# A change to a kernel

A Trainium2 kernel in raw Bass. Each change is traced through the code before it is run; then its result is given, and at the end why.

## The inputs

From the reference program:

~~~python
D_MODEL = 1024
BATCH = 1
SEQ = 256
DEPTH = 2
DEC_BATCH = 8
DEC_SEQ = 4
PAST_LEN = 2048
PAGE_SIZE = 128
A_WIDTH = D_MODEL
A_GROUPS = 8
A_GROUP_DIM = A_WIDTH // A_GROUPS
A_CHUNK = 128
R_HEADS = 4
R_QK_DIM = D_MODEL // R_HEADS
R_V_DIM = 2 * R_QK_DIM
R_QK_WIDTH = R_HEADS * R_QK_DIM
R_V_WIDTH = R_HEADS * R_V_DIM
R_CHUNK = 128
ROPE_BASE = 10000.0
IN_COLS = 2 * A_WIDTH + 2 * R_QK_WIDTH + 2 * R_V_WIDTH + 2 * D_MODEL
N_GROUPS = 4
EXPERTS_PER_GROUP = 8
N_EXPERTS = N_GROUPS * EXPERTS_PER_GROUP
TOP_K = 2
EXPERT_DIM = 256
EPS = 1e-6
kernel_name = "hybrid_gmlp_retention_hmoe_decode_step"
_drawn_inputs = setup_inputs
def setup_inputs(seed: int = 0) -> dict:
    key = jax.random.key(seed)
    ks = jax.random.split(key, 24)
    nrm = jax.random.normal
    D = D_MODEL
    f32 = jnp.float32
    return {
        "x_prompt": nrm(ks[0], (BATCH, SEQ, D), f32),
        "x_sample": nrm(ks[1], (DEC_BATCH, DEC_SEQ, D), f32),
        "state_ret": 0.05 * nrm(ks[2], (DEPTH, DEC_BATCH, R_HEADS, R_QK_DIM, R_V_DIM), f32),
        "c_prompt": nrm(ks[3], (BATCH, D), f32),
        "c_sample": nrm(ks[4], (DEC_BATCH, D), f32),
        "w_mod": 0.5 * D ** -0.5 * nrm(ks[5], (DEPTH, D, 6 * D), f32),
        "b_mod": 0.02 * nrm(ks[6], (DEPTH, 6 * D), f32),
        "norm1_g": 1.0 + 0.02 * nrm(ks[7], (DEPTH, D), f32),
        "w_in": D ** -0.5 * nrm(ks[8], (DEPTH, D, IN_COLS), f32),
        "ln_v_g": 1.0 + 0.02 * nrm(ks[9], (DEPTH, A_WIDTH), f32),
        "ln_v_b": 0.02 * nrm(ks[10], (DEPTH, A_WIDTH), f32),
        "w_s": A_CHUNK ** -0.5 * nrm(ks[11], (DEPTH, A_GROUPS, A_CHUNK, A_CHUNK), f32),
        "b_s": 1.0 + 0.02 * nrm(ks[12], (DEPTH, A_GROUPS, A_CHUNK), f32),
        "w_a_out": A_WIDTH ** -0.5 * nrm(ks[13], (DEPTH, A_WIDTH, D), f32),
        "w_b_out": R_V_WIDTH ** -0.5 * nrm(ks[14], (DEPTH, R_V_WIDTH, D), f32),
        "w_o": D ** -0.5 * nrm(ks[15], (DEPTH, D, D), f32),
        "norm2_g": 1.0 + 0.02 * nrm(ks[16], (DEPTH, D), f32),
        "w_router_group": D ** -0.5 * nrm(ks[17], (DEPTH, D, N_GROUPS), f32),
        "b_router_group": 0.01 * nrm(ks[18], (DEPTH, N_GROUPS), f32),
        "w_router_expert": D ** -0.5 * nrm(ks[19], (DEPTH, D, N_EXPERTS), f32),
        "b_router_expert": 0.01 * nrm(ks[20], (DEPTH, N_EXPERTS), f32),
        "w_gate": D ** -0.5 * nrm(ks[21], (DEPTH, N_EXPERTS, D, EXPERT_DIM), f32),
        "w_up": D ** -0.5 * nrm(ks[22], (DEPTH, N_EXPERTS, D, EXPERT_DIM), f32),
        "w_down": EXPERT_DIM ** -0.5 * nrm(ks[23], (DEPTH, N_EXPERTS, EXPERT_DIM, D), f32),
        "final_g": 1.0 + 0.02 * nrm(jax.random.fold_in(key, 99), (D,), f32),
    }
def setup_inputs(seed=0):
    import zlib
    import numpy as np
    out = dict(_drawn_inputs(seed))
    spreads = {}
    factors = {'ln_v_g': 2.761,
     'ln_v_b': 2.86,
     'b_s': 7.474,
     'norm2_g': 3.329,
     'b_router_group': 8.0,
     'b_router_expert': 6.963,
     'final_g': 2.856}
    for name, (base, spread) in spreads.items():
        noise = np.random.default_rng([zlib.crc32(name.encode()), seed]).standard_normal(out[name].shape)
        drawn = base * np.exp(spread * noise) if base else spread * noise
        out[name] = __import__('jax').numpy.asarray(drawn.astype(out[name].dtype))
    for name, factor in factors.items():
        out[name] = (out[name] * factor).astype(out[name].dtype)
    return out
~~~

## The kernel

This version passes the check below. Parts that the changes do not touch are left out, as marked.

~~~python
import math
from contextlib import ExitStack
import numpy as np
import concourse.bass as bass
from concourse import mybir
D = 1024
SEQ = 256
DEPTH = 2
NB, NT = 8, 4
NS = NB * NT
TOK = SEQ + NS
PAST = 2048
P = 128
KT = D // P
HEADS, DK, DV = 4, 256, 512
QKW, VW = HEADS * DK, HEADS * DV
GROUPS, PER_GROUP, FE = 4, 8, 256
NE = GROUPS * PER_GROUP
# ... lines 19 to 22 left out
CAP = 64
OCAP = 128
PACK = 2 * TOK
HEAD = TOK + CAP
TAIL = PACK - HEAD
HGW = PACK + OCAP
PAIRS = NE // 2
NOVER = (2 * TOK) // (CAP + 1)
MODS = 12
SLOT_STEPS = (
    [("mod", i) for i in range(MODS)] + [(kind, i) for kind in ("v", "u", "ga", "a", "q", "k") for i in range(2)]
    + [("vr", i) for i in range(4)] + [("gr", i) for i in range(4)] + [("st", i) for i in range(NB)]
    + [("gb", 0), ("gb", 1)] + [("b", i) for i in range(4)] + [("o", 0), ("o", 1)]
)
SLOT_OF = {s: n for n, s in enumerate(SLOT_STEPS)}
TOKEN_SLOTS = len(SLOT_STEPS)
# ... lines 39 to 44 stand in the diff
    gmlp = (
        [("v", 0), ("v", 1), ("u", 0), ("lnfold", 0), ("u", 1), ("lnfold", 1)]
        + [("mix", i) for i in range(4)] + [("mixs", j) for j in range(4)]
        + [("ga", 0), ("ga", 1), ("a", 0), ("a", 1)]
    )
    late = [("mod", (l, i)) for i in (range(4, MODS) if l == 0 else range(AHEAD, 10))]
    columns = [(kind, i) for kind in ("q", "k") for i in range(2)] + [("vr", i) for i in range(4)]
    spread = []
    for n, step in enumerate(columns):
        spread += [step] + late[n:n + 1]
        if n == min(len(late), len(columns) - 1):
            spread += [("fold", "token"), ("scale", 2)]
# ... lines 57 to 72 stand in the diff
LAST_MODS = [[("mod", (1, i)) for i in range(4, AHEAD)], []]
GROUPS_OF_MODS = {
    (0, "start"): [(0, i) for i in range(4)],
    (0, "token"): [(0, i) for i in range(4, MODS)],
# ... lines 77 to 81 left out
FOLD_OF = {m: (l, name, n) for (l, name), group in GROUPS_OF_MODS.items() for n, m in enumerate(group)}
YBANK = 7
def tiles_of(step, l):
    kind, i = step
    if kind in ("v", "vr", "gr"):
        return ["p0", "p1", "s"]
    if kind in ("u", "ga", "a", "q", "k", "gb", "o"):
        return ["c0", "c1", "c2", "c3"]
    if kind == "mod":
        return ["modp"]
    if kind == "b":
        return ["c0", "c1"]
# ... lines 94 to 109 stand in the diff
    return ["t"]
TILES, used = {}, [0] * 8
def use(key, b):
    TILES[key] = (b, used[b])
# ... lines 114 to 121 left out
for _l in range(DEPTH):
    if _l == 0:
        use((0, "ss1"), YBANK)
    for _s in STEPS[_l]:
# ... lines 126 to 132 left out
        if _s[0] == "mod" or _s[0] == "fold" and waiting is not None and FOLD_OF[waiting[1][1]][0:2] == (_l, _s[1]):
# ... lines 134 to 152 left out
        kind, i = _s
# ... lines 154 to 156 left out
        elif _s in SLOT_OF:
# ... lines 158 to 173 left out
for _key in LOADS:
    if _key[1][0] == "st":
# ... lines 176 to 178 left out
def row_of(key):
    l, step = key
    if step[0] == "mod":
        m, i = step[1]
        return m * LAYER_SLOTS + SLOT_OF["mod", i]
    if step[0] == "pair":
        return l * LAYER_SLOTS + TOKEN_SLOTS + 3 * step[1] + step[2]
    return l * LAYER_SLOTS + SLOT_OF[step]
CONSTS = {}
_at = 0
# ... lines 189 to 196 stand in the diff
    CONSTS[_name] = (_at, _width)
    _at += _width
CW = _at
CFIRST = P + ROWS + 1
# ... lines 201 to 203 left out
for _name, _width in [
    ("bmod", 6 * KT), ("g1", KT), ("g2", KT), ("lng", D), ("lnb", D), ("lngs", 2 * P), ("lnbs", 2 * P),
    ("bs", 8 * P), ("wst", 8 * P), ("bss", 8 * NS), ("wss", 2 * NS), ("wr", KT * 36), ("br", 1),
# ... lines 207 to 209 left out
PW = _at
def decay(head):
    return math.log1p(-(2.0 ** (-5 - head)))
def constants():
    f = np.float32
    c = np.zeros((P, CW), f)
    def put(name, value):
        at, width = CONSTS[name]
        c[:, at:at + width] = np.asarray(value, f).reshape(P, width)
    p = np.arange(P)
    put("ident", np.eye(P))
    put("modfold", (p[:, None] % NS == np.arange(ROWS)[None, :]))
    put("tri", p[:, None] < p[None, :])
    put("tri_copies", p[:, None] < p[None, :] % NS)
    put("tri_incl", p[:, None] <= p[None, :])
    put("fold", (p[:, None] % NS == p[None, :] % NS) * 0.25)
    half = DK // 2
    inv_freq = np.power(f(10000.0), -np.arange(half, dtype=f) / f(half)).astype(f)
    pos = np.concatenate([np.arange(SEQ), np.tile(PAST + np.arange(NT), NB)]).astype(f)
    angle = (inv_freq[:, None] * pos[None, :]).astype(f)
    put("cos", np.cos(angle))
    put("sin", np.sin(angle))
    g = np.array([decay(h) for h in range(HEADS)])
# ... lines 233 to 240 stand in the diff
    h, b, s = p // NS, p % NS // NT, p % NT
    same = (h[:, None] == h[None, :]) & (b[:, None] == b[None, :]) & (s[None, :] >= s[:, None])
# ... lines 243 to 248 stand in the diff
    put("iota8", np.broadcast_to(np.arange(8) - 64, (P, 8)))
    e = np.arange(NE)
    put("iota32", np.broadcast_to(e - 576, (P, NE)))
    put("base32", np.broadcast_to(e * CAP, (P, NE)))
# ... lines 253 to 255 left out
    put("novr", np.broadcast_to(np.arange(NOVER), (P, NOVER)))
    put("gurow", np.broadcast_to(TOKEN_SLOTS + e // 2 * 3 + e % 2, (P, NE)))
    put("drow", np.broadcast_to(TOKEN_SLOTS + e // 2 * 3 + 2, (P, NE)))
    put("dhalf", np.broadcast_to(e % 2, (P, NE)))
    return c
QK_AT = 0
MERGED_AT = QK_AT + 2 * KT * TOK
VV_AT = MERGED_AT + KT * TOK
# ... lines 264 to 273 left out
def build(nc, stream, consts, params, x_in, c_in, gfin, y_out, state_out, state_sample_out, v_out):
    f32, i32 = mybir.dt.float32, mybir.dt.int32
    ALU, ACT, AX = mybir.AluOpType, mybir.ActivationFunctionType, mybir.AxisListType
    with ExitStack() as ctx:
        def sb(name, shape, dt=f32):
            return ctx.enter_context(nc.sbuf_tensor(name, shape, dt))
        def sem(name):
            return ctx.enter_context(nc.semaphore(name))
        ring = [sb(f"ring{r}", [P, SLOT]) for r in range(RING)]
        cst = sb("cst", [P, CW])
        prm = sb("prm", [P, PW])
        xT = sb("xT", [P, KT, TOK])
        hT = sb("hT", [P, KT, TOK])
        cT = sb("cT", [P, KT, 32])
        mods = sb("mods", [P, DEPTH, 6 * KT, ROWS])
        bias_next = sb("bias_next", [P, 6 * KT])
        scaled = sb("scaled", [P, KT, ROWS])
        modp = sb("modp", [P, 2, 512])
        ones = sb("ones", [P, P])
        spare = sb("spare", [P, 1])
        work = sb("work", [P, WORK])
        rope = sb("rope", [P, 2, TOK])
        stats = sb("stats", [P, 2, 6])
# ... lines 297 to 304 stand in the diff
        novf = sb("novf", [1, 2])
        novi = sb("novi", [1, 2], i32)
        otab = sb("otab", [1, 4, NOVER], i32)
        offi = sb("offi", [1, NE], i32)
        gfs = sb("gfs", [P, KT])
        ovd = sb("ovd", [P, KT * TOK])
        slotcol = sb("slotcol_now", [P, 1])
        ps = [ctx.enter_context(nc.psum_tensor(f"ps{b}", [P, 512], f32)) for b in range(8)]
        def C(name):
            at, width = CONSTS[name]
            return cst[:, at:at + width]
        def R(name):
            at, width = PARAMS[name]
            return prm[:, at:at + width]
        def cut(ap, *shape):
            if len(shape) == 1:
                return ap
            names = "abc"[:len(shape)]
            return ap.rearrange(f"p ({' '.join(names)}) -> p {' '.join(names)}", **dict(zip(names, shape)))
        def W(at, *shape):
            return cut(work[:, at:at + int(np.prod(shape))], *shape)
        qT = W(QK_AT, KT, TOK)
        kT = W(QK_AT + KT * TOK, KT, TOK)
        bT = W(QK_AT, 2 * KT, TOK)
        merged = W(MERGED_AT, KT, TOK)
        vn = W(VV_AT, 2, D)
        vns = W(VV_AT + 2 * D, 2, P)
        uT = W(VV_AT + 2 * D + 2 * P, KT, TOK)
        vr = W(VV_AT, 2, VW)
        vrs = W(VV_AT + 2 * VW, DV)
        sgb = cut(ovd[:, :], KT, TOK)
        sg = W(SG_AT, 2, VW)
        sgs = W(SG_AT + 2 * VW, DV)
        mixed = W(SG_AT, 512)
# ... lines 339 to 345 stand in the diff
            place[0] += int(np.prod(shape))
            return W(at, *shape)
        xs = [W(0, KT, P)]
        ovw = work[:, KT * P:KT * P + SLOT]
        psel = X(3, PACK)
        htok = X(3, D)
        place[0] = KT * P + SLOT
        square = {1: W(place[0], KT, TOK), 2: W(SG_AT, KT, TOK)}
        hg = X(KT, HGW)
        ot1, ot2 = W(place[0], NOVER, NE), W(place[0] + NOVER * NE, NOVER, NE)
        pick12, above = W(place[0], 2, 3, NE), W(place[0] + NOVER * NE, 3, NE)
        pt = X(2, TOK)
        rows4 = X(4, TOK)
        hid = X(4, 64)
        hidT = X(2 * P)
        yslot = X(D)
        first_xs = cut(yslot, KT, P)
        part = X(TOK)
        diag = cut(prm[:, bs_at:bs_at + 3 * 4 * P], 3 * 4, P)
        over_hid = cut(ovd[:, 2 * D:2 * D + 4 * 64], 4, 64)
        xs.append(W(place[0], KT, P))
# ... lines 367 to 371 left out
        otf, obe, rowoff, vals, packed = X(4, NOVER), X(3, NE), X(NE), X(3, 4), X(2, 3)
        lgs = X(3, P)
        assert place[0] <= WORK
# ... lines 375 to 396 left out
        ln_ready = sem("ln_ready")
        fold_ready = sem("fold_ready")
        v_stored = sem("v_stored")
# ... lines 400 to 406 stand in the diff
        x_ready = sem("x_ready")
        exp_in = sem("exp_in")
        exp_out = sem("exp_out")
# ... lines 410 to 428 left out
        def wait_reads(eng, keys, free=None):
            least = {}
            for key in keys:
                b, u = TILES[key]
                least[b] = max(least.get(b, 0), u + 1)
            if free is not None:
                b, u = TILES[free]
                least[b] = max(least.get(b, 0), u)
            for b, value in least.items():
                if value > 0:
                    eng.wait_ge(acc_free[b], value)
        def wait_free(pe, key, reads=()):
            wait_reads(pe, reads, free=key)
            return ps[bank(key)]
        def wait_made(eng, key):
            b, u = TILES[key]
            eng.wait_ge(acc_ready[b], u + 1)
            return ps[b]
        def made(ins, key):
            ins.then_inc(acc_ready[bank(key)], 1)
        def taken(ins, key):
            ins.then_inc(acc_free[bank(key)], 1)
# ... lines 451 to 454 left out
        def tiles(l, step, names):
            return [(l, step, name) for name in names]
        def mod_of(l):
            return mods[:, l, :, :]
        def row(ap, index):
            return ap[bass.ds(index, 1), :, :].rearrange("o p w -> (o p) w")
        block = ctx.enter_context(nc.Block())
        @block.sync
        def _(sp):
            def load(n):
                sp.dma_start(ring[n % RING][:, :], row(stream, row_of(LOADS[n]))).then_inc(slot_loaded[n % RING], 16)
            def load_half(n, half):
                cols = slice(half * SLOT // 2, (half + 1) * SLOT // 2)
                landed = rest_of_slot if half else slot_loaded
                sp.dma_start(ring[n % RING][:, cols], row(stream, row_of(LOADS[n]))[:, cols]).then_inc(landed[n % RING], 16)
            sp.dma_start(cT[:, :, :], c_in).then_inc(c_loaded, 16)
            sp.dma_start(xT[:, :, :], x_in).then_inc(x_loaded, 16)
            sp.dma_start(prm[:, 0:PFIRST], params[0, :, 0:PFIRST]).then_inc(head_loaded, 16)
# ... lines 473 to 476 left out
            for n in range(RING, len(LOADS)):
                if n == RING + 1:
                    sp.dma_start(cst[:, CFIRST:CW], consts[:, CFIRST:CW]).then_inc(rest_loaded, 16)
                    sp.dma_start(gfs[:, :], gfin).then_inc(rest_loaded, 16)
                    sp.dma_start(prm[:, PFIRST:PW], params[0, :, PFIRST:PW]).then_inc(params_loaded[0], 16)
# ... lines 482 to 499 left out
            sp.wait_ge(rf_stored, 16 * HEADS * DEPTH)
        @block.gpsimd
        def _(pool):
# ... lines 503 to 505 left out
            def inverse_root(l, n):
# ... lines 507 to 512 left out
                pool.tensor_tensor(rstd[:, m:m + 1], rstd[:, m:m + 1], C("half"), ALU.pow).then_inc(rstd_ready, 1)
            for l in range(DEPTH):
                if l > 0:
                    pool.wait_ge(x_ready, (norm_of(l, 1) - 1) * KT + 1)
                    pool.dma_start(prm[:, PFIRST:PW], params[l, :, PFIRST:PW]).then_inc(params_loaded[l], 16)
                pool.wait_ge(params_loaded[l], 16)
                wss = cut(R("wss"), 2, NS)
                mask = C("mixmask").rearrange("p (o t) -> p o t", o=1).broadcast_to([P, 2, NS])
                pool.tensor_tensor(wss, wss, mask, ALU.mult).then_inc(mask_ready, 1)
# ... lines 522 to 525 left out
                for step in STEPS[l]:
# ... lines 527 to 531 left out
                    elif step == ("lnfold", 1):
# ... lines 533 to 535 left out
                        pool.dma_start(row(v_out, l), work[:, VV_AT + 2 * D:VV_AT + 2 * D + 2 * P]).then_inc(v_stored, 16)
                        pool.memset(prm[:, ln_at:ln_at + 2 * D], 0.0).then_inc(qm_zero, 1)
                    elif kind == "st":
                        if i == 0:
                            wait_reads(pool, [(l, ("kts", 0), "t")])
                        for b in range(2) if i == 0 else range(i + 1, min(i + 2, NB)):
                            if b >= 2:
                                wait_made(pool, (l, ("st", b - 2), f"1{HEADS - 1}"))
                            pool.tensor_tensor(kzm[:, b % 2, :], kzs[:, :], C("zetas")[:, b:b + 1].broadcast_to([P, DK]), ALU.mult).then_inc(kzm_ready, 1)
# ... lines 545 to 561 left out
                if l + 1 < DEPTH:
                    pool.dma_start(prm[:, 0:PFIRST], params[l + 1, :, 0:PFIRST]).then_inc(head_next, 16)
                first = pool.value_load(novi[0:1, 0:1], min_val=0, max_val=DEPTH * NOVER)
                number = pool.value_load(novi[0:1, 1:2], min_val=0, max_val=NOVER)
                with pool.If(number > 0):
                    wait_made(pool, (l, ("pair", 0), f"g{KT // 2 - 1}"))
                    with pool.Fori(0, number) as n:
# ... lines 569 to 574 left out
                        pool.dma_start(ovw, row(stream, l * LAYER_SLOTS + gu)).then_inc(over_gu_loaded, 16)
                        pool.wait_ge(over_down_made, o + 1)
                        pool.dma_start(ovd[:, 0:2 * D], halves[bass.ds(l * LAYER_SLOTS + dn, 1), bass.ds(half, 1), :, :].rearrange("s q p w -> (s q p) w")).then_inc(over_down_loaded, 16)
# ... lines 578 to 582 left out
        def _(pe):
            pending = []
            def mm(out, lhsT, rhs, start, stop, **k):
                return nc.tensor.matmul(out, lhsT, rhs, start=start, stop=stop, **k)
# ... lines 587 to 647 left out
            def gather(keys, four, cols, at):
                for k in range(4 * four, 4 * four + 4):
                    out = wait_free(pe, keys[k % 4]) if at == 0 else ps[bank(keys[k % 4])]
# ... lines 651 to 666 left out
            for l in range(DEPTH):
                for step in STEPS[l]:
# ... lines 669 to 721 left out
                    elif kind == "kts":
# ... lines 723 to 727 left out
                        made(last, (l, step, "t"))
                    elif kind == "scs":
                        out = wait_free(pe, (l, step, "t"))
                        for dt in range(2):
                            for h in range(HEADS):
                                last = mm(out[32 * h:32 * h + 32, 0:NS], kT[:, 2 * h + dt, SAMPLES], qT[:, 2 * h + dt, SAMPLES],
                                          dt == 0, dt == 1, skip_group_check=True)
                        made(last, (l, step, "t"))
                    elif kind == "kt":
                        out = wait_free(pe, (l, step, "t"))
                        for c in range(2):
                            for dt in range(2):
                                last = transposed(out[:, (2 * c + dt) * P:(2 * c + dt) * P + P], kT[:, 2 * i + dt, c * P:c * P + P], C("ident"))
                        made(last, (l, step, "t"))
                    elif kind == "sc":
# ... lines 743 to 771 stand in the diff
                            wait_free(pe, (l, "ysample"), [(l, ("scs", 0), "t")] + [(l, ("vr", m), "s") for m in range(4)])
                            mm(out[:, :], scs[:, :], vrs, True, False, skip_group_check=True)
                            pe.wait_ge(qm_ready, l + 1)
                        state = cut(slot(l, step)[:, :], HEADS, 2, DV)
                        def outer(dt):
                            for h in range(HEADS):
                                wait_free(pe, (l, step, f"{dt}{h}"))
                            for h in range(HEADS):
                                key = (l, step, f"{dt}{h}")
                                made(mm(ps[bank(key)][:, :], kzm[32 * h:32 * h + 32, i % 2, dt * P:dt * P + P],
                                        vrs[32 * h:32 * h + 32, :], True, True), key)
                        for dt in range(2):
                            for h in range(HEADS):
                                last = mm(out[32 * h:32 * h + 32, :], qm[:, i, 2 * h + dt, :], state[:, h, dt, :],
                                          False, i == NB - 1 and dt == 1, skip_group_check=True)
                            if i == NB - 1 and dt == 1:
                                made(last, (l, "ysample"))
                            if dt == 0:
                                pe.wait_ge(kzm_ready, l * NB + i + 1)
# ... lines 791 to 812 left out
                    elif kind == "htok":
                        for j in range(5):
                            if j == 1:
                                out = wait_free(pe, (l, step, "lgt"), [(l, ("logits", 0), "lg")])
# ... lines 817 to 848 left out
                    elif kind == "gather":
                        pe.wait_ge(sel_ready, l * 2 + 1)
                        for four in range(2):
# ... lines 852 to 857 left out
                            else:
                                wait_reads(pe, tiles(l, ("htok", 0), [f"h{j}" for j in range(5)]))
# ... lines 860 to 862 left out
                for p in range(PAIRS):
# ... lines 864 to 876 left out
                    if p == 0:
# ... lines 878 to 885 left out
                        with pe.If(number > 0):
                            wait_reads(pe, tiles(l, pair, [f"g{n}" for n in range(KT // 2)] + ["bc0", "bc1", "bc2"]))
                            with pe.Fori(0, number) as n:
# ... lines 889 to 907 left out
                                for ft in range(KT):
# ... lines 909 to 911 left out
                                    mm(out[:, 0:TOK], yslot[:, ft * P:ft * P + P], pt[:, 0, :], True, True).then_inc(over_sum_made, 1)
                            pe.wait_ge(over_sum_taken, (first + number) * KT + 1)
                    if p >= 1:
                        wait_reads(pe, tiles(l, ("pair", p - 1), ("y0", "y1")))
# ... lines 916 to 935 left out
                wait_reads(pe, tiles(l, ("pair", PAIRS - 1), ("y0", "y1")))
# ... lines 937 to 947 left out
        def _(act):
            def apply(out, in_, func, **k):
                return act.activation(out, in_, func, **k)
            def store_state(l, b):
                wait_reads(act, [(l, ("st", b), f"1{HEADS - 1}")])
# ... lines 953 to 960 stand in the diff
                else:
                    act.wait_ge(x_ready, (m - 1) * KT + f + 1)
                apply(square[2 - (m + 1) % 2][:, f, :], xT[:, f, :], ACT.Square).then_inc(square_ready, 1)
            def load_sqrt():
                apply(spare[:, :], C("eps"), ACT.Sqrt)
            def root(key):
                out = wait_made(act, key)
                taken(apply(rms, out[:, 0:TOK], ACT.Sqrt, scale=1.0 / D, bias=C("eps")), key)
            def mod_out(l, step):
                out = wait_made(act, (l, step, "modp"))
                taken(apply(modp[:, MOD_TURN[step[1]] % 2, :], out[:, :], ACT.Copy), (l, step, "modp"))
            def silu_gate(out, dst, experts):
                gate = cut(out, experts, 2, 64)[:, :, 0, :]
                return apply(dst, gate, ACT.Silu)
            def windows(l, p):
                if p == 0:
                    act.wait_ge(offsets_ready, l + 1)
                    wait_reads(act, tiles(l, ("gather", 0), [f"g{k}" for k in range(KT)]))
                if p == 1:
                    wait_reads(act, tiles(l, ("pair", 0), [f"g{k}" for k in range(KT // 2)]))
# ... lines 981 to 986 left out
            apply(cT[:, :, :], cT[:, :, :], ACT.Silu).then_inc(silu_c_ready, 1)
            act.wait_ge(head_loaded, 48)
            load_sqrt()
            for l in range(DEPTH):
                n_var = 3
                for step in STEPS[l]:
# ... lines 993 to 1021 left out
                    elif kind in ("ga", "gb"):
                        dst = merged if kind == "ga" else sgb
                        for c in range(4):
                            out = wait_made(act, (l, step, f"c{c}"))
                            taken(apply(dst[:, 4 * i + c, :], out[:, 0:TOK], ACT.Sigmoid), (l, step, f"c{c}"))
                    elif kind in ("vr", "gr"):
                        if step == ("vr", 0):
                            act.wait_ge(v_stored, l * 16 + 16)
                        dst, dsts, func = (vr, vrs, ACT.Copy) if kind == "vr" else (sg, sgs, ACT.Silu)
                        for tt in range(2):
                            out = wait_made(act, (l, step, f"p{tt}"))
                            heads = cut(dst[:, tt, :], HEADS, DV)[:, :, i * P:i * P + P]
                            taken(apply(heads, cut(out[:, :], HEADS, P), func), (l, step, f"p{tt}"))
                        out = wait_made(act, (l, step, "s"))
                        taken(apply(dsts[:, i * P:i * P + P], out[:, 0:P], func), (l, step, "s"))
                    elif kind == "st" and i >= 1:
                        store_state(l, i - 1)
                    elif kind == "kts":
                        out = wait_made(act, (l, step, "t"))
# ... lines 1041 to 1064 stand in the diff
                        apply(sgs, sgs, ACT.Copy, scale=rstd[:, n_var % 2:n_var % 2 + 1]).then_inc(b_ready, 1)
                        n_var += 1
                    elif kind == "bts":
                        out = wait_made(act, (l, step, "t"))
                        for c in range(4):
                            dst = bT.rearrange("p (h c) t -> p h c t", c=4)[:, :, c, SAMPLES]
                            last = apply(dst, cut(out[:, c * P:c * P + P], HEADS, NS), ACT.Copy)
                        taken(last, (l, step, "t"))
                    elif kind == "bt" and i % 2 == 0:
                        out = wait_made(act, (l, step, "t"))
                        tt, q = i // 4, i % 4
                        taken(apply(bT[:, 4 * q:4 * q + 4, tt * P:tt * P + P], cut(out[:, :], 4, P), ACT.Copy), (l, step, "t"))
# ... lines 1077 to 1094 left out
                    elif kind == "gather":
                        for n in range(2):
                            act.wait_ge(exp_in, l * 2 + n + 1)
                            if n == 0:
                                apply(eg, g4, ACT.Exp).then_inc(exp_out, 1)
                            else:
                                apply(col[:, 8, :], col[:, 7, :], ACT.Exp).then_inc(exp_out, 1)
# ... lines 1102 to 1106 left out
                for p in range(PAIRS):
# ... lines 1108 to 1110 left out
                    if p == 0:
# ... lines 1112 to 1121 left out
                        with act.If(number > 0):
                            wait_reads(act, tiles(l, pair, [f"g{k}" for k in range(KT // 2)]))
                            with act.Fori(0, number) as n:
# ... lines 1125 to 1127 left out
                                apply(xs[0][:, :, :], hg[:, :, bass.ds(at, OCAP)], ACT.Copy).then_inc(over_xs_ready, 1)
# ... lines 1129 to 1131 left out
                                apply(hidT[:, :], ps[3][:, 0:2 * P], ACT.Copy).then_inc(over_hidden, 1)
                                act.wait_ge(over_down_made, o + 2)
                                apply(yslot[:, 0:512], ps[4][:, :], ACT.Copy).then_inc(over_hidden, 1)
# ... lines 1135 to 1140 left out
                    out = wait_made(act, (l, pair, "y0"))
# ... lines 1142 to 1153 left out
        def _(dve):
# ... lines 1155 to 1177 left out
            def take_mod(group=None):
                if not waiting or group is not None and FOLD_OF[waiting[0][1][1]][0:2] != group:
# ... lines 1180 to 1189 left out
            def scale(l, n):
# ... lines 1191 to 1219 left out
                        dve.tensor_scalar(psel[:, tt, cols], C("iota")[:, cols], packed[:, 0, tt:tt + 1], None, ALU.is_equal)
# ... lines 1221 to 1223 left out
                        last = dve.scalar_tensor_tensor(sel, C("iota")[:, cols], packed[:, 1, tt:tt + 1], sel, ALU.is_equal, ALU.add)
# ... lines 1225 to 1256 left out
            def choose(l):
# ... lines 1258 to 1281 left out
                dve.tensor_tensor(above, pick12[:, 0, :, :], pick12[:, 1, :, :], ALU.add).then_inc(counts_ready, 1)
                dve.tensor_tensor(delta, m2, m1, ALU.subtract).then_inc(exp_in, 1)
            def places(l):
# ... lines 1285 to 1301 left out
                dve.tensor_copy(nbb[0:NE, :], diff[0:NE, 2:3].broadcast_to([NE, P])).then_inc(counts_ready, 1)
# ... lines 1303 to 1314 left out
                wait_made(dve, (l, ("htok", 0), "h4"))
                dve.memset(hT[:, :, :], 0.0)
                dve.memset(hg[:, :, PACK:HGW], 0.0)
            def offsets(l):
# ... lines 1319 to 1340 left out
                dve.wait_ge(rf_stored, (l + 1) * 16 * HEADS)
# ... lines 1342 to 1376 left out
            for l in range(DEPTH):
                n_var = 3
                for step in STEPS[l]:
# ... lines 1380 to 1465 left out
                    elif kind in ("q", "k"):
                        dst = qT if kind == "q" else kT
                        for pair in range(2):
                            h = 2 * i + pair
                            x1 = wait_made(dve, (l, step, f"c{2 * pair}"))[:, 0:TOK]
                            x2 = wait_made(dve, (l, step, f"c{2 * pair + 1}"))[:, 0:TOK]
                            y1, y2 = dst[:, 2 * h, :], dst[:, 2 * h + 1, :]
# ... lines 1473 to 1477 left out
                            taken(dve.tensor_tensor(y1, y1, rope[:, 0, :], ALU.subtract), (l, step, f"c{2 * pair}"))
                            taken(dve.tensor_tensor(y2, y2, rope[:, 1, :], ALU.add), (l, step, f"c{2 * pair + 1}"))
                            settle()
                    elif kind == "scs":
                        dve.wait_ge(qm_zero, l + 1)
                        xis = C("xis").rearrange("p (m b t) -> p m b t", m=KT, b=NB)
                        for b in range(NB):
                            last = dve.tensor_tensor(qm[:, b, :, NT * b:NT * b + NT], qT[:, :, SEQ + NT * b:SEQ + NT * b + NT], xis[:, :, b, :], ALU.mult)
                        last.then_inc(qm_ready, 1)
                        out = wait_made(dve, (l, step, "t"))
                        each = out[:, 0:NS].rearrange("p (o t) -> p o t", o=1).broadcast_to([P, HEADS, NS])
# ... lines 1489 to 1498 stand in the diff
                        settle()
                        out = wait_made(dve, key)
                        moments_of([out[:, :]], n_var, l)
                        settle()
                        rows = sg[:, c, i * DV:i * DV + DV]
                        if step == ("r1", 0):
# ... lines 1505 to 1515 stand in the diff
                            for h in range(HEADS):
                                key = (l, step, f"{dt}{h}")
                                out = wait_made(dve, key)
                                taken(dve.scalar_tensor_tensor(state[:, h, dt, :], state[:, h, dt, :], math.exp(decay(h) * NT), out[:, :], ALU.mult, ALU.add), key)
                    elif kind == "ysum":
# ... lines 1521 to 1531 left out
                    elif kind == "b":
                        for c in range(2):
                            f = 2 * i + c
                            if f == 0:
                                wait_reads(dve, [(l, ("gb", s), f"c{cc}") for s in range(2) for cc in range(4)])
# ... lines 1537 to 1552 left out
                for p in range(PAIRS):
# ... lines 1554 to 1558 left out
                    if p == 0:
                        wait_reads(dve, tiles(l, pair, ("bc0", "bc1", "bc2")))
                        first = dve.value_load(novi[0:1, 0:1], min_val=0, max_val=DEPTH * NOVER)
                        number = dve.value_load(novi[0:1, 1:2], min_val=0, max_val=NOVER)
                        with dve.If(number > 0):
                            dve.tensor_scalar(slotcol[:, :], slotcol[:, :], float(NE * CAP), None, ALU.add)
                            settle()
                            with dve.Fori(0, number) as n:
# ... lines 1567 to 1574 left out
                                for ft in range(KT):
                                    dve.wait_ge(over_sum_made, o * KT + (ft + 1))
                                    out = ps[SUM_BANKS[ft % len(SUM_BANKS)]]
                                    dve.tensor_tensor(hT[:, ft, :], hT[:, ft, :], out[:, 0:TOK], ALU.add).then_inc(over_sum_taken, 1)
# ... lines 1579 to 1592 left out
                    out = wait_made(dve, (l, pair, "y1"))
                    taken(dve.tensor_copy(yslot[:, 512:1024], out[:, :]), (l, pair, "y1"))
# ... lines 1595 to 1629 left out
        for (kind, i), n in SLOT_OF.items():
# ... lines 1631 to 1659 left out
        def put(name, value):
            at, width = PARAMS[name]
            params[ll][:, at:at + width] = value.reshape(P, width)
# ... lines 1663 to 1707 left out
~~~

## The check

Each version is built for the chip and then run in the instruction-level simulator with its race detector on. The run must end, and the outputs must be finite and agree with the reference within bounds. A version can fail by a data race, a semaphore race, a deadlock, NaN or inf, wrong values, a read of memory that it has not written, or a refusal by the build. The simulator fills memory that was never written with NaN and refuses most reads of bytes that still belong to an earlier tile.

## Change 1, to the kernel above

~~~diff
--- before.py
+++ after.py
@@ -39,6 +39,7 @@
 MOE_SLOTS = NE // 2 * 3
 LAYER_SLOTS = TOKEN_SLOTS + MOE_SLOTS
 AHEAD = 6
+LATE_FINAL = [(2,), (2, 3)]
 def layer_steps(l):
     early = [("mod", (0, i)) for i in range(4)] + [("fold", "start"), ("scale", 1), ("affine", 1)] if l == 0 else [("affine", 1)]
     begin = [("rstd", 1)] + early
@@ -57,16 +58,16 @@
     retention = (
         [("kts", 0), ("scs", 0), ("kt", 0), ("sc", 0)]
         + [("gr", 0), ("st", 0), ("gr", 1), ("st", 1), ("gr", 2), ("st", 2), ("gr", 3), ("st", 3)]
-        + [("r1", 0), ("gb", 0), ("st", 4), ("y", 0), ("kt", 1), ("sc", 1), ("st", 5), ("r1", 1), ("y", 1)]
-        + [("kt", 2), ("sc", 2), ("st", 6), ("r1", 2), ("y", 2), ("kt", 3), ("sc", 3), ("st", 7), ("r1", 3), ("y", 3)]
+        + [("r1", 0), ("gb", 0), ("st", 4), ("y", 0), ("f", 0), ("fout", 0), ("kt", 1), ("sc", 1), ("st", 5), ("r1", 1), ("y", 1), ("f", 1), ("fout", 1)]
+        + [("kt", 2), ("sc", 2), ("st", 6), ("r1", 2), ("y", 2), ("kt", 3), ("sc", 3), ("st", 7), ("r1", 3), ("y", 3)] + ([] if 3 in LATE_FINAL[l] else [("f", 3), ("fout", 3)])
         + [("ysum", 0), ("gb", 1), ("bts", 0)] + [("bt", i) for i in range(8)]
         + [("b", i) for i in range(4)]
     )
-    ahead = [("mod", (1, i)) for i in range(4)] if l == 0 else [("mod", (1, 10)), ("mod", (1, 11)), ("busy", 8), ("busy", 6)]
+    ahead = [("mod", (1, i)) for i in range(4)] if l == 0 else [("mod", (1, 10)), ("mod", (1, 11)), ("f", 3), ("busy", 6)]
     group = ("fold", "next" if l == 0 else "gate")
     route = (
-        [("ssq", 2), ("o", 0), ("o", 1), ahead[0], ("rstd", 2), ahead[1], ("busy", 6), ("affine", 2), ("logits", 0), ("htok", 0)]
-        + [ahead[2]] + ([("busy", 3)] if l == 0 else []) + [("place", 0), ahead[3], ("gather", 0), ("offsets", 0), group]
+        [("ssq", 2), ("o", 0), ("o", 1), ahead[0], ("rstd", 2), ahead[1], ("f", 2), ("affine", 2), ("fout", 2), ("logits", 0), ("htok", 0)]
+        + [ahead[2]] + ([("busy", 3)] if l == 0 else [("fout", 3)]) + [("place", 0), ahead[3], ("gather", 0), ("offsets", 0), group]
     )
     return begin + gmlp + spread + retention + route
 STEPS = [layer_steps(l) for l in range(DEPTH)]
@@ -94,16 +95,18 @@
     if kind == "st":
         return [f"{dt}{h}" for dt in range(2) for h in range(HEADS)]
     if kind == "r1":
-        return ["r0", "r1", "y0"]
+        return ["y0"]
     if kind == "y":
-        return ["y1", "f0", "f1"]
+        return ["y1"]
+    if kind == "f":
+        return ["f0", "f1"]
     if kind == "htok":
         return ["lgt"] + [f"h{j}" for j in range(5)]
     if kind == "place":
         return ["pos", "cnt"]
     if kind == "gather":
         return [f"g{k}" for k in range(KT // 2)] + ["ob"] + [f"g{k}" for k in range(KT // 2, KT)]
-    if kind in ("ysum", "offsets", "ssq", "scale", "affine", "fold", "rstd", "busy"):
+    if kind in ("ysum", "offsets", "ssq", "scale", "affine", "fold", "rstd", "busy", "fout"):
         return []
     if kind == "logits":
         return ["lg"]
@@ -189,8 +192,8 @@
 for _name, _width in [
     ("ident", P), ("modfold", ROWS), ("eps", 1),
     ("tri", P), ("tri_incl", P), ("tri_copies", P), ("fold", P), ("cos", TOK), ("sin", TOK),
-    ("decay", HEADS * P), ("xi", HEADS * P), ("xis", 2 * HEADS * NS), ("masks", P), ("mixmask", NS),
-    ("zeta", HEADS), ("zetas", NB), ("iota", PACK), ("iota4", 4), ("iota8", 8), ("iota32", NE),
+    ("decay", 2 * HEADS * P), ("xis", 2 * HEADS * NS), ("masks", P), ("mixmask", NS),
+    ("zeta", HEADS), ("zeta0", HEADS), ("zetas", NB), ("iota", PACK), ("iota4", 4), ("iota8", 8), ("iota32", NE),
     ("base32", NE), ("slotcol", 1), ("half", 1), ("novr", NOVER), ("gurow", NE),
     ("drow", NE), ("dhalf", NE),
 ]:
@@ -233,8 +236,8 @@
     d = p[None, :] - p[:, None]
     scale = DK ** -0.5
     dec = np.where(d[:, None, :] >= 0, np.exp(g[None, :, None] * np.maximum(d, 0)[:, None, :]), 0.0) * scale
-    put("decay", dec)
-    put("xi", np.broadcast_to(np.exp(g[:, None] * (p + 1.0)), (P, HEADS, P)))
+    cross = np.exp(g[None, :, None] * (P + d)[:, None, :]) * scale
+    put("decay", np.concatenate([dec, cross], axis=2))
     t4 = np.arange(NT)
     xis = np.broadcast_to(np.exp(g[:, None] * (t4 + 1.0))[None, :, None, None, :], (P, HEADS, 2, NB, NT))
     put("xis", xis)
@@ -243,6 +246,7 @@
     put("masks", np.where(same, np.exp(g[h][:, None] * np.maximum(s[None, :] - s[:, None], 0)), 0.0) * scale)
     put("mixmask", same[:NS, :NS][p % NS])
     put("zeta", np.exp(g[None, :] * (P - 1.0 - p[:, None])) * scale)
+    put("zeta0", np.exp(g[None, :] * (2 * P - 1.0 - p[:, None])) * scale)
     put("zetas", (b[:, None] == np.arange(NB)[None, :]) * np.exp(g[h] * (NT - 1.0 - s))[:, None] * scale)
     put("iota", np.broadcast_to(np.arange(PACK), (P, PACK)))
     put("iota4", np.broadcast_to(np.arange(4) - 64, (P, 4)))
@@ -297,8 +301,7 @@
         moments = sb("moments", [P, 4, 2])
         rstd = sb("rstd", [P, 2])
         kz = sb("kz", [P, 2, DK])
-        scT = sb("scT", [P, 2, P])
-        qx = sb("qx", [P, 2, P])
+        scT = sb("scT", [P, 3, P])
         kzs = sb("kzs", [P, DK])
         kzm = sb("kzm", [P, 2, DK])
         scs = sb("scs", [P, P])
@@ -339,7 +342,8 @@
         rms = rope[:, 1, :]
         ln_at, bs_at = PARAMS["lng"][0], PARAMS["bs"][0]
         qm = cut(prm[:, ln_at:ln_at + 2 * D], NB, KT, NS)
-        r1 = cut(prm[:, bs_at:bs_at + 2 * D], 2, 2, DV)
+        rf = cut(prm[:, bs_at:bs_at + 2 * D], 2, 2, DV)
+        kz_late = cut(prm[:, ln_at:ln_at + D], 2, 2, DK)
         place = [0]
         def X(*shape):
             at = place[0]
@@ -400,7 +404,6 @@
         mask_ready = sem("mask_ready")
         qm_zero = sem("qm_zero")
         qm_ready = sem("qm_ready")
-        qx_ready = sem("qx_ready")
         kzm_ready = sem("kzm_ready")
         rf_stored = sem("rf_stored")
         b_ready = sem("b_ready")
@@ -743,29 +746,25 @@
                         out = wait_free(pe, (l, step, "t"))
                         for c in range(2):
                             for dt in range(2):
-                                last = mm(out[:, c * P:c * P + P], kT[:, 2 * i + dt, c * P:c * P + P],
-                                          qT[:, 2 * i + dt, c * P:c * P + P], dt == 0, dt == 1)
+                                last = mm(out[:, 2 * c * P:2 * P + c * P], kT[:, 2 * i + dt, c * P:c * P + P],
+                                          qT[:, 2 * i + dt, c * P:2 * P], dt == 0, dt == 1)
                         made(last, (l, step, "t"))
                     elif kind == "r1":
                         values = vr[:, 0, i * DV:i * DV + DV]
-                        for dt in range(2):
-                            key = (l, step, f"r{dt}")
-                            out = wait_free(pe, key, [(l, ("kt", i), "t")] + [(l, ("vr", n), t) for n in range(4) for t in ("p0", "p1")])
-                            made(mm(out[:, :], kz[:, 0, dt * P:dt * P + P], values, True, True), key)
-                        out = wait_free(pe, (l, step, "y0"), [(l, ("sc", i), "t")])
+                        out = wait_free(pe, (l, step, "y0"), [(l, ("sc", i), "t")] + [(l, ("vr", n), t) for n in range(4) for t in ("p0", "p1")])
                         made(mm(out[:, :], scT[:, 0, :], values, True, True), (l, step, "y0"))
                     elif kind == "y":
-                        values = vr[:, 1, i * DV:i * DV + DV]
                         out = wait_free(pe, (l, step, "y1"))
-                        mm(out[:, :], scT[:, 1, :], values, True, False)
-                        pe.wait_ge(qx_ready, l * HEADS + i + 1)
+                        for c in range(2):
+                            last = mm(out[:, :], scT[:, 1 + c, :], vr[:, c, i * DV:i * DV + DV], c == 0, c == 1)
+                        made(last, (l, step, "y1"))
+                    elif kind == "f":
+                        keys = (kz if i < 2 else kz_late[:, i - 2, :, :])
                         for dt in range(2):
-                            wait_reads(pe, [(l, ("r1", i), f"r{dt}")])
-                            last = mm(out[:, :], qx[:, dt, :], r1[:, i % 2, dt, :], False, dt == 1)
-                        made(last, (l, step, "y1"))
-                        for dt in range(2):
-                            out = wait_free(pe, (l, step, f"f{dt}"))
-                            made(mm(out[:, :], kz[:, 1, dt * P:dt * P + P], values, True, True), (l, step, f"f{dt}"))
+                            out = wait_free(pe, (l, step, f"f{dt}"), [(l, ("kt", i), "t")])
+                            for c in range(2):
+                                last = mm(out[:, :], keys[:, c, dt * P:dt * P + P], vr[:, c, i * DV:i * DV + DV], c == 0, c == 1)
+                            made(last, (l, step, f"f{dt}"))
                     elif kind == "st":
                         out = ps[YBANK]
                         if i == 0:
@@ -953,8 +952,8 @@
                 r = LOAD_AT[l, ("st", b)] % RING
                 act.dma_start(row(state_sample_out, l * NB + b), ring[r][:, :]).then_inc(state_stored[r], 16)
             def store_final(l, h):
-                wait_reads(act, tiles(l, ("y", h), ("f0", "f1")))
-                act.dma_start(row(state_out, l * HEADS + h), r1[:, h % 2, :, :].rearrange("p d e -> p (d e)")).then_inc(rf_stored, 16)
+                wait_reads(act, tiles(l, ("f", h), ("f0", "f1")))
+                act.dma_start(row(state_out, l * HEADS + h), rf[:, h % 2, :, :].rearrange("p d e -> p (d e)")).then_inc(rf_stored, 16)
             def square_of(m, f):
                 if m == 0:
                     act.wait_ge(x_loaded, 16)
@@ -1041,24 +1040,32 @@
                         taken(apply(kzs[:, :], out[:, 0:DK], ACT.Copy), (l, step, "t"))
                     elif kind == "kt":
                         out = wait_made(act, (l, step, "t"))
-                        taken(apply(kz[:, :, :], cut(out[:, :], 2, DK), ACT.Copy, scale=C("zeta")[:, i:i + 1]), (l, step, "t"))
+                        keys = (kz if i < 2 else kz_late[:, i - 2, :, :])
+                        apply(keys[:, 0, :], out[:, 0:DK], ACT.Copy, scale=C("zeta0")[:, i:i + 1])
+                        taken(apply(keys[:, 1, :], out[:, DK:2 * DK], ACT.Copy, scale=C("zeta")[:, i:i + 1]), (l, step, "t"))
                     elif kind in ("r1", "y"):
                         if kind == "r1":
-                            if i >= 2:
-                                act.wait_ge(rf_stored, l * (16 * HEADS) + 16 * (i - 1))
-                            if i >= 1:
+                            if i >= 1 and i - 1 not in LATE_FINAL[l]:
                                 store_final(l, i - 1)
-                            for dt in range(2):
-                                out = wait_made(act, (l, step, f"r{dt}"))
-                                taken(apply(r1[:, i % 2, dt, :], out[:, :], ACT.Copy), (l, step, f"r{dt}"))
                         c = 0 if kind == "r1" else 1
                         wait_reads(act, [(l, step, f"y{c}")])
                         act.wait_ge(rstd_ready, l * VARS + n_var + 1)
                         rows = sg[:, c, i * DV:i * DV + DV]
                         apply(rows, rows, ACT.Copy, scale=rstd[:, n_var % 2:n_var % 2 + 1]).then_inc(b_ready, 1)
                         n_var += 1
+                    elif kind == "fout":
+                        if i >= 2:
+                            act.wait_ge(rf_stored, l * (16 * HEADS) + 16 * (i - 1))
+                        for dt in range(2):
+                            key = (l, ("f", i), f"f{dt}")
+                            out = wait_made(act, key)
+                            taken(apply(rf[:, i % 2, dt, :], out[:, :], ACT.Copy), key)
+                    elif kind == "place":
+                        for h in LATE_FINAL[l]:
+                            store_final(l, h)
                     elif kind == "ysum":
-                        store_final(l, HEADS - 1)
+                        if 3 not in LATE_FINAL[l]:
+                            store_final(l, 3)
                         store_state(l, NB - 1)
                         wait_reads(act, [(l, "ysample")])
                         act.wait_ge(rstd_ready, l * VARS + n_var + 1)
@@ -1489,10 +1496,9 @@
                         taken(dve.tensor_tensor(cut(scs[:, :], HEADS, NS), each, cut(C("masks"), HEADS, NS), ALU.mult), (l, step, "t"))
                     elif kind == "sc":
                         out = wait_made(dve, (l, step, "t"))
-                        mask = C("decay")[:, i * P:i * P + P].rearrange("p (o t) -> p o t", o=1).broadcast_to([P, 2, P])
-                        taken(dve.tensor_tensor(scT[:, :, :], cut(out[:, 0:2 * P], 2, P), mask, ALU.mult), (l, step, "t"))
-                        xi = C("xi")[:, i * P:i * P + P].rearrange("p (o t) -> p o t", o=1).broadcast_to([P, 2, P])
-                        dve.tensor_tensor(qx[:, :, :], qT[:, 2 * i:2 * i + 2, P:2 * P], xi, ALU.mult).then_inc(qx_ready, 1)
+                        mask = C("decay")[:, 2 * i * P:2 * i * P + 2 * P]
+                        dve.tensor_tensor(scT[:, 0:2, :], cut(out[:, 0:2 * P], 2, P), cut(mask, 2, P), ALU.mult)
+                        taken(dve.tensor_tensor(scT[:, 2, :], out[:, 2 * P:3 * P], mask[:, 0:P], ALU.mult), (l, step, "t"))
                     elif kind in ("r1", "y"):
                         c = 0 if kind == "r1" else 1
                         key = (l, step, f"y{c}")
@@ -1505,11 +1511,6 @@
                             wait_reads(dve, [(l, ("gr", n), t) for n in range(4) for t in ("p0", "p1")])
                         taken(dve.scalar_tensor_tensor(rows, out[:, :], moments[:, n_var % 2, 0:1], rows, ALU.subtract, ALU.mult), key)
                         n_var += 1
-                        if kind == "y":
-                            for dt in range(2):
-                                out = wait_made(dve, (l, step, f"f{dt}"))
-                                r = r1[:, i % 2, dt, :]
-                                taken(dve.scalar_tensor_tensor(r, r, math.exp(decay(i) * P), out[:, :], ALU.mult, ALU.add), (l, step, f"f{dt}"))
                     elif kind == "st":
                         state = cut(ring[LOAD_AT[l, step] % RING][:, :], HEADS, 2, DV)
                         for dt in range(2):
~~~

### Trace

**Step 1. Hunks in order.**
- `LATE_FINAL` is added. `STEPS` gains `f` and `fout`. Layer 0 runs f0, f1, f3, then f2 in the route. Layer 1 runs f0, f1, then f2 after `("rstd", 2)` and f3 after `("htok", 0)`. Some `busy` fillers go.
- `tiles_of`: `r1` keeps `y0`, `y` keeps `y1`, `f` owns `f0`, `f1`, and `fout` has none.
- Constants: `decay` doubles, `xi` goes, `zeta0` comes.
- Buffers: `scT` has 3 planes, `qx` goes, `r1` becomes `rf` (same bytes), and `kz_late` sits on the first D columns of `qm`.
- Semaphore `qx_ready` goes.
- PE: `sc`, `r1`, `y`, `f`.
- ACT: `store_final`, `kt`, `r1`/`y`, `fout`, `place`, `ysum`.
- DVE: `sc` writes three planes; the `f` update after `y` goes.

**Step 2. The algebra.** The old cross term was `xi` exp(g(q+1)) times `zeta` exp(g(P-1-k))·scale, which is exp(g(P+q-k))·scale. The new `cross` is `np.exp(g*(P + d)) * scale` with d = q-k, so it is equal. The old final state was r·exp(gP) plus the chunk 1 term. `zeta0` has exponent 2P-1-k, which carries that factor. The concatenation gives [P, HEADS, 2P], matching width `2 * HEADS * P`. The values agree.

**Step 3. PE `sc` shapes.** For c=0 the output is 0:256 and the moving operand `qT[..., 0:256]`. For c=1 the output is 256:384 and the moving operand 128:256. The c=1 start clears the bank's bits, but the c=0 group has already stopped, so nothing is lost. DVE puts columns 0:256 into planes 0 and 1 and 256:384 into plane 2. `y` pairs plane 1 with `vr` chunk 0 and plane 2 with chunk 1. Correct.

**Step 4. `qx_ready` removal.** Its increment in DVE `sc` and its wait in PE `y` go together. `y` reads `scT` planes 1 and 2; `r1` has already waited on `(l, ("sc", i), "t")`, whose release is on the plane 2 write. The other write precedes it on DVE's in-order queue. No orphan wait remains.

**Step 5. `kz` reuse.** Can `kt` 1 overwrite `kz` while f0 reads it? ACT runs `("fout", 0)` before `kt` 1, and its `wait_made(act, key)` needs the f0 matmuls done. Ordered.

**Step 6. `kz_late` on `qm`.** `qm` is [8, 8, 32], 256 columns per sample. `kz_late[:, 0]` covers samples 0 and 1, `kz_late[:, 1]` samples 2 and 3. ACT writes plane 0 after PE's `kt` 2, which PE issues after `st` 5. The Trainium skill's TensorE page says matmuls complete in program order, so `qm` samples 0 to 3 have been read by then. Closed.

**Step 7. `rf_stored` counts.** Layer 0: store 0 at `r1` 1, store 1 at `r1` 2, and `fout` 3 waits for 32 with exactly those two issued. `fout` 2 later waits for 16, already passed. Layer 1: stores 0 and 1 are issued, `r1` 3 issues none, `ysum` issues none, and `fout` 2 waits for 64+16 = 80 while up to 96 can arrive.

Can 80 be reached with store 0 unfinished? Both DMAs increment by 16. The Trainium skill's DMA page says a later DMA's early engine completions can fill such a count. `fout` 2 then writes `rf[:, 0]`, the source of store 0. No printed ACT line in between waits for 96. The old code waited for 16 with a single store issued. So, by the count alone, this wait could be met by different increments. Whether the detector credits DMAs of one queue with an order is not shown.

**Step 8. Does `vr` live long enough for the late f?** The work offsets:
- `VV_AT` = 4608 + 2304 = 6912.
- `vr` is 2×2048, so 6912 to 11008.
- Head 3 of chunk 0 is at 8448 to 8960; head 3 of chunk 1 is at 6912+2048+1536 = 10496 to 11008.

The route overlays: a state slot cut as (4, 2, 512) makes SLOT 4096, so `place[0] = KT * P + SLOT` is 5120. `hg = X(KT, HGW)` with HGW = 576+128 = 704 takes 5632, ending at 10752. Then `pick12 = W(place[0], 2, 3, NE)` is 10752 to 10944. That lies inside chunk 1 of head 3. `above` starts at 10752 + 8·32 = 11008, just outside.

**Step 9. f2 against these overlays.** f2 comes before `logits` and `htok` on PE. DVE's choice needs the logits, which PE makes later. `psel` and `htok` end at 4800, below `vr`. `square[2]` is at `SG_AT`, whose value is left out. f2 meets no shown conflict.

**Step 10. f3 in layer 1 against `pick12`.** PE order is htok, f3, place. f3 reads `vr[:, c, 1536:2048]` for c = 0 and 1. DVE's `choose` has near its end `dve.tensor_tensor(above, pick12[:, 0, :, :], pick12[:, 1, :, :], ALU.add).then_inc(counts_ready, 1)`, so `pick12` is filled before that increment; the filling lines are left out.

Could a DVE wait there follow f3? The only PE products after f3 and before `place` are f3's own tiles, and the diff gives DVE no wait on them. PE's `place` counts need `above`, so a DVE wait on a `place` tile before filling `pick12` would be circular. The data DVE does need, `lgt`, is made at j==1 inside `htok`, before f3. Nothing printed orders the `pick12` write after f3's read of 10752 to 10944. The removed `("busy", 8)` in that position carried no named `vr` tile. This is a write against an unordered read.

**Step 11. `hg` padding.** `dve.memset(hg[:, :, PACK:HGW], 0.0)` touches 8512 to 8640 (k=4) and 10624 to 10752 (k=7), also inside head 3. It waits on `htok` `h4`, which precedes f3. It follows the `nbb` line, which probably follows a wait on a `place` tile; lines 1285 to 1301 are left out, so this one may be ordered.

**Step 12. Rest.** The diag area shares `rf` bytes; `dve.wait_ge(rf_stored, (l + 1) * 16 * HEADS)` covers all four stores, and ACT issues the late ones at `place`, before `offsets`. No deadlock shows: `fout` 3 in layer 1 waits for 96, which stores 0 and 1 supply.

**Step 13. Weighing.** One fault and one doubt stand, both in layer 1. The `pick12` overlay on `vr` is unordered on every schedule, as no semaphore orders DVE's choice after f3. The `rf_stored` wait of 80 is met earlier in program order, but depends on how the detector treats two stores of one queue. The forecast is a data race, with a semaphore race as the alternative.

Verdict before the run: it fails with a data race (chance of passing: 10 in 100).

### Result

The version failed with a data race.

~~~text
RaceCondition: Single-core race (core 0)
WRITE(work) without proper synchronization with prior op READ(work) which is PE instruction #3636, but this WRITE is only synchronized with PE instructions through #3612.
Prior Instruction I-6013 :  PE Matmult out=[dt.float32@ps3_set:[[512, 128], [1, 512]]] in=[dt.float32@work_set+10496:[[16128, 128], [1, 512]], dt.float32@prm_set+960:[[5281, 128], [1, 128]]] start_tensor_calc=False stop_tensor_calc=True tile_size=(128, 128) tile_position=(0, 0)  update:S[acc_ready3]++1
Current Instruction I-11271 : DVE TensorTensor out=[dt.float32@work_set+10752:[[16128, 128], [1, 192]]] in=[dt.float32@cst_set+3270:[[3440, 128], [0, 2], [0, 3], [1, 32]], dt.float32@work_set+14565:[[16128, 128], [1, 6], [0, 32]]] op=AluOpType.is_gt 
~~~

## Trying a fix

Step 10 found this fault: PE #3636 is f3 of layer 1 reading `vr` from 10496, and DVE I-11271 fills `pick12` at 10752, synchronized only through #3612. The repair must put f3 before `lgt`. Step 7's wait for 80 is also raised, so that it counts both issued stores.

~~~diff
--- before.py
+++ after.py
@@ -67,6 +67,7 @@
     group = ("fold", "next" if l == 0 else "gate")
     route = (
-        [("ssq", 2), ("o", 0), ("o", 1), ahead[0], ("rstd", 2), ahead[1], ("f", 2), ("affine", 2), ("fout", 2), ("logits", 0), ("htok", 0)]
-        + [ahead[2]] + ([("busy", 3)] if l == 0 else [("fout", 3)]) + [("place", 0), ahead[3], ("gather", 0), ("offsets", 0), group]
+        [("ssq", 2), ("o", 0), ("o", 1), ahead[0], ("rstd", 2), ahead[1], ("f", 2), ("affine", 2), ("fout", 2), ("logits", 0)]
+        + ([] if l == 0 else [ahead[2], ("fout", 3)]) + [("htok", 0)]
+        + ([ahead[2], ("busy", 3)] if l == 0 else []) + [("place", 0), ahead[3], ("gather", 0), ("offsets", 0), group]
     )
     return begin + gmlp + spread + retention + route
@@ -1056,5 +1057,5 @@
                     elif kind == "fout":
                         if i >= 2:
-                            act.wait_ge(rf_stored, l * (16 * HEADS) + 16 * (i - 1))
+                            act.wait_ge(rf_stored, l * (16 * HEADS) + 32)
                         for dt in range(2):
                             key = (l, ("f", i), f"f{dt}")
~~~

PE now issues f3 before `lgt`, so a DVE wait on `lgt`, likely the one before `choose`, also covers f3's reads, and the `h4` wait covers them before the `hg` padding. `fout` 3 moves with f3, so `htok` tiles never wait for a bank that ACT frees later. The count of 96 is reachable from stores 0 and 1. The remaining risk is the left-out bank assignment, since the tiles of `htok` now follow those of f3. Chance of passing: 83 in 100.

The patched version passed the check.

The pass confirms that the reported pair is gone with f3 ahead of `htok`; the patched version was not run on a chip. That DVE's covering wait is on `lgt` was a guess at left-out lines, and so was the bank claim. The overlay stays, and the move puts its write after f3's reads, giving up f3 as PE work between `htok` and `place`. That f3 must come before `lgt` was too strong: another layout could have kept `pick12` off `vr`. Such a layout would also have to clear `above`, which starts at 11008. The count of 96 was not tested alone.

## Why change 1 failed

The rule comes from the message: a write to bytes of `work` must be ordered after PE's last read of them, and DVE had waited only for an earlier PE instruction.

The Trainium skill's architecture page calls unsynchronized access to the same memory a real hazard. On a chip (not run), an early DVE write would corrupt values of head 3's final state.

Before the change, `f0` and `f1` were made in `y`, ahead of `logits`.

The trace in hindsight. Step 10 decided it, on the ranges that step 8 computed. Step 10 rested partly on the left-out lines that fill `pick12`, and the message settles that doubt. Step 11 guessed at left-out lines for the `hg` memset. The message does not name that pair, and the patched version keeps the memset, now with f3 issued before the `h4` tile that it waits for.

Step 7's wait recounts correctly: 80 awaited with stores 0 and 1 both issued. No run shown reports it. The patched version does not have it: in layer 1 `fout` waits for 64 + 32 = 96, all that the two issued stores can bring.

To carry over. When a change moves a matmul, or any other read, later in the step order, list the operand's byte range and every overlay of the same scratch buffer. Check that each later writer of an overlay is ordered after the read at its new position: for a matmul, for example, by a wait on that matmul or on a later matmul, directly or through another engine.
